# A change to a kernel

A Trainium2 kernel in Tile for eight cores. Each change is traced through the code before it is run; then its result is given, and at the end why.

## The reference

~~~python
import math
import jax, jax.numpy as jnp
from jax import lax
import numpy as np
D_MODEL = 2048
BATCH = 1
SEQ = 512
DEPTH = 1
EPS = 1e-6
MLA_HEADS = 8
QK_NOPE_DIM = 128
QK_ROPE_DIM = 64
V_HEAD_DIM = 128
QK_HEAD_DIM = QK_NOPE_DIM + QK_ROPE_DIM
Q_LORA_RANK = 512
KV_LORA_RANK = 512
MLA_WIDTH = MLA_HEADS * V_HEAD_DIM
CONV_GROUPS = 8
CONV_GROUP_DIM = 128
CONV_WIDTH = CONV_GROUPS * CONV_GROUP_DIM
MIX_WIDTH = MLA_WIDTH + CONV_WIDTH
CONV_KERNEL = 3
ROPE_THETA = 10000.0
Q_BLOCK = 128
IN_SPLITS = (Q_LORA_RANK, KV_LORA_RANK, QK_ROPE_DIM, CONV_WIDTH, CONV_WIDTH, CONV_WIDTH)
IN_WIDTH = sum(IN_SPLITS)
D_FF = 5632
kernel_name = "hymba_mla_shortconv_convffn_encoder_block"
def rmsnorm(x, g):
    xf = x.astype(jnp.float32)
    y = xf * lax.rsqrt(jnp.mean(xf * xf, axis=-1, keepdims=True) + EPS)
    return (y * g.astype(jnp.float32)).astype(x.dtype)
def conv3_centred(h, w):
    hp = jnp.pad(h, ((0, 0), (1, 1), (0, 0)))
    return hp[:, :-2] * w[0] + hp[:, 1:-1] * w[1] + hp[:, 2:] * w[2]
def rope_tables(seq, dim, dtype):
    pos = jnp.arange(seq, dtype=jnp.float32)
    inv_freq = 1.0 / (ROPE_THETA ** (jnp.arange(0, dim, 2, dtype=jnp.float32) / dim))
    ang = pos[:, None] * inv_freq[None, :]
    return jnp.cos(ang).astype(dtype), jnp.sin(ang).astype(dtype)
def apply_rope(x, cos, sin):
    half = x.shape[-1] // 2
    x1, x2 = x[..., :half], x[..., half:]
    c = cos[None, :, None, :]
    s = sin[None, :, None, :]
    return jnp.concatenate([x1 * c - x2 * s, x1 * s + x2 * c], axis=-1)
def dense_bidirectional_attention(q, k, v):
    b, s, h, dqk = q.shape
    dv = v.shape[-1]
    nb = s // Q_BLOCK
    scale = 1.0 / math.sqrt(dqk)
    qb = q.reshape(b, nb, Q_BLOCK, h, dqk).transpose(1, 0, 2, 3, 4)
    def one_block(q_blk):
        scores = jnp.einsum('bqhd,bkhd->bhqk', q_blk, k).astype(jnp.float32) * scale
        probs = jax.nn.softmax(scores, axis=-1).astype(v.dtype)
        return jnp.einsum('bhqk,bkhd->bqhd', probs, v)
    out = lax.map(one_block, qb)
    return out.transpose(1, 0, 2, 3, 4).reshape(b, s, h, dv)
def setup_float32(seed: int = 0) -> dict:
    key = jax.random.key(0)
    ks = jax.random.split(key, 20)
    f32 = jnp.float32
    def w(k, shape, fan_in):
        return jax.random.normal(k, shape, f32) * (fan_in ** -0.5)
    def gain(k, shape):
        return 1.0 + 0.02 * jax.random.normal(k, shape, f32)
    L = DEPTH
    return {
        "x": jax.random.normal(ks[0], (BATCH, SEQ, D_MODEL), f32),
        "attn_norm_g": gain(ks[1], (L, D_MODEL)),
        "w_in": w(ks[2], (L, D_MODEL, IN_WIDTH), D_MODEL),
        "q_a_norm_g": gain(ks[3], (L, Q_LORA_RANK)),
        "kv_a_norm_g": gain(ks[4], (L, KV_LORA_RANK)),
        "w_q_b": w(ks[5], (L, Q_LORA_RANK, MLA_HEADS * QK_HEAD_DIM), Q_LORA_RANK),
        "w_kv_b": w(ks[6], (L, KV_LORA_RANK, MLA_HEADS * (QK_NOPE_DIM + V_HEAD_DIM)), KV_LORA_RANK),
        "sc_conv_w": w(ks[7], (L, CONV_KERNEL, CONV_WIDTH), CONV_KERNEL),
        "out_norm_attn_g": gain(ks[8], (L, MLA_WIDTH)),
        "out_norm_conv_g": gain(ks[9], (L, CONV_WIDTH)),
        "w_o": w(ks[10], (L, MIX_WIDTH, D_MODEL), MIX_WIDTH),
        "ffn_norm_g": gain(ks[11], (L, D_MODEL)),
        "w_ffn_up": w(ks[12], (L, D_MODEL, 2 * D_FF), D_MODEL),
        "ffn_conv_w": w(ks[13], (L, CONV_KERNEL, 2 * D_FF), CONV_KERNEL),
        "ffn_conv_b": 0.01 * jax.random.normal(ks[14], (L, 2 * D_FF), f32),
        "w_ffn_down": w(ks[15], (L, D_FF, D_MODEL), D_FF),
        "final_norm_g": gain(ks[16], (D_MODEL,)),
    }
def reference_float32(x, attn_norm_g, w_in, q_a_norm_g, kv_a_norm_g, w_q_b, w_kv_b,
              sc_conv_w, out_norm_attn_g, out_norm_conv_g, w_o, ffn_norm_g,
              w_ffn_up, ffn_conv_w, ffn_conv_b, w_ffn_down, final_norm_g):
    b, s, _ = x.shape
    cos, sin = rope_tables(s, QK_ROPE_DIM, x.dtype)
    split_points = list(np.cumsum(IN_SPLITS)[:-1])
    for l in range(DEPTH):
        h = rmsnorm(x, attn_norm_g[l])
        z = h @ w_in[l]
        c_q, c_kv, k_rope, gate_b, gate_c, sc_h = jnp.split(z, split_points, axis=-1)
        q = (rmsnorm(c_q, q_a_norm_g[l]) @ w_q_b[l]).reshape(b, s, MLA_HEADS, QK_HEAD_DIM)
        q = jnp.concatenate([q[..., :QK_NOPE_DIM], apply_rope(q[..., QK_NOPE_DIM:], cos, sin)], axis=-1)
        kv = (rmsnorm(c_kv, kv_a_norm_g[l]) @ w_kv_b[l]).reshape(b, s, MLA_HEADS, QK_NOPE_DIM + V_HEAD_DIM)
        k_nope, v = kv[..., :QK_NOPE_DIM], kv[..., QK_NOPE_DIM:]
        k_pe = apply_rope(k_rope[:, :, None, :], cos, sin)
        k = jnp.concatenate([k_nope, jnp.broadcast_to(k_pe, (b, s, MLA_HEADS, QK_ROPE_DIM))], axis=-1)
        attn = dense_bidirectional_attention(q, k, v).reshape(b, s, MLA_WIDTH)
        y_conv = gate_b * conv3_centred(gate_c * sc_h, sc_conv_w[l])
        merged = jnp.concatenate([rmsnorm(attn, out_norm_attn_g[l]),
                                  rmsnorm(y_conv, out_norm_conv_g[l])], axis=-1)
        x = x + merged @ w_o[l]
        h = rmsnorm(x, ffn_norm_g[l])
        u = conv3_centred(h @ w_ffn_up[l], ffn_conv_w[l]) + ffn_conv_b[l]
        g, val = u[..., :D_FF], u[..., D_FF:]
        x = x + (jax.nn.silu(g) * val) @ w_ffn_down[l]
    return rmsnorm(x, final_norm_g)
_first_inputs = setup_float32
def setup_float32(seed=0):
    import zlib
    import numpy as np
    out = dict(_first_inputs(seed))
    spreads = {}
    factors = {'q_a_norm_g': 5.785,
     'kv_a_norm_g': 3.702,
     'out_norm_attn_g': 5.523,
     'out_norm_conv_g': 5.283,
     'ffn_norm_g': 5.075,
     'ffn_conv_b': 8.0,
     'final_norm_g': 2.907}
    for name, (base, spread) in spreads.items():
        noise = np.random.default_rng([zlib.crc32(name.encode()), seed]).standard_normal(out[name].shape)
        drawn = base * np.exp(spread * noise) if base else spread * noise
        out[name] = __import__('jax').numpy.asarray(drawn.astype(out[name].dtype))
    for name, factor in factors.items():
        out[name] = (out[name] * factor).astype(out[name].dtype)
    return out
_narrow_inputs = setup_float32
def setup_float32(seed=0):
    out = dict(_narrow_inputs(seed))
    wider = {'out_norm_attn_g': 3.41, 'out_norm_conv_g': 3.41, 'ffn_conv_b': 3.01, 'final_norm_g': 3.26}
    for name, times in wider.items():
        mean = out[name].mean()
        out[name] = (mean + times * (out[name] - mean)).astype(out[name].dtype)
    return out
_drawn_inputs = setup_float32
def setup_float32(seed=0):
    import zlib
    import numpy as np
    out = dict(_drawn_inputs(seed))
    spreads = {}
    factors = {}
    for name, (base, spread) in spreads.items():
        noise = np.random.default_rng([zlib.crc32(name.encode()), seed]).standard_normal(out[name].shape)
        drawn = base * np.exp(spread * noise) if base else spread * noise
        out[name] = __import__('jax').numpy.asarray(drawn.astype(out[name].dtype))
    for name, factor in factors.items():
        out[name] = (out[name] * factor).astype(out[name].dtype)
    return out
def setup_inputs():
    return {k: jnp.asarray(v).astype(jnp.bfloat16) for k, v in setup_float32(0).items()}
def reference(**inputs):
    out = reference_float32(**{k: v.astype(jnp.float32) for k, v in inputs.items()})
    return jax.tree.map(lambda v: v.astype(jnp.bfloat16), out)
~~~

## The kernel

This version passes the check below. Parts that the changes do not touch are left out, as marked.

~~~python
import math
import ml_dtypes
import numpy as np
from concourse import bass, mybir
BF = mybir.dt.bfloat16
F32 = mybir.dt.float32
HF = mybir.dt.float16
ACTF = mybir.ActivationFunctionType
OP = mybir.AluOpType
AX = mybir.AxisListType
PE = mybir.EngineType.PE
SP = mybir.EngineType.SP
EPS = 1e-6
S8 = ("core_a", "core_b", "hbm")
GROUPS = [list(range(8))]
NT = 4
# ... lines 17 to 29 left out
def _tables():
    pos = np.arange(512, dtype=np.float32)
# ... lines 32 to 34 left out
    rope = np.concatenate([cos, cos, -sin, sin], axis=0)
    eye = np.eye(128, dtype=np.float32)
    dup = np.zeros((128, 128), np.float32)
    for k in range(128):
        dup[k, k % 64] = 1.0
        dup[k, k % 64 + 64] = 1.0
    return np.concatenate([eye, dup], axis=1).astype(ml_dtypes.bfloat16), rope.astype(np.float16)
def kernel(tc, ins, outs):
    nc = tc.nc
    out = outs[0]
    V, A, G, T = nc.vector, nc.scalar, nc.gpsimd, nc.tensor
    x = ins["x"]
    w_in = ins["w_in"]
    def dep(later, earlier):
        tc.add_manual_dep(
            later.ins,
            earlier.ins.name,
            mybir.DependencyInfo(mybir.DependencyClass.Sync, mybir.DependencyReason.DATA),
            reason="load order",
        )
    from contextlib import ExitStack
# ... lines 56 to 62 stand in the diff
            return ps.tile(shape, dt, name=name, tag="small", bufs=2)
        tabb = cp.tile([128, 256], BF, name="tabb")
        eye = tabb[:, 0:128]
        dup = tabb[:, 128:256]
        ropet = cp.tile([128, 512], HF, name="ropet")
        rope = ropet[:]
        onesb = cp.tile([128, 128], BF, name="onesb")
# ... lines 70 to 79 stand in the diff
        uv = [cp.tile([128, 16, c], BF, name=f"uv{i}") for i, c in enumerate(UC)]
        wd = cp.tile([128, 5, 8, 256], BF, name="wd")
        wdh = cp.tile([128, 4, 256], BF, name="wdh")
        gfin = cp.tile([128, 256], BF, name="gfin")
        r3 = [cp.tile([128, 8, 516], BF, name=f"r3{h}") for h in range(2)]
        x2 = cp.tile([128, NT, 256], F32, name="x2")
        r2b = cp.tile([128, 512], F32, name="r2b")
        p1 = tc.sbuf_pool(name="p1", bufs=1)
        q1 = p1.__enter__()
        xT = [q1.tile([128, 8, 512], BF, name=f"xT{i}") for i in range(2)]
        rC = q1.tile([128, 8, 66], BF, name="rC")
        xra = q1.tile([64, 8, 256], BF, name="xra")
        xr = q1.tile([128, NT, 256], BF, name="xr")
        xo2 = q1.tile([64, 2048], BF, name="xo2")
        wg = [q1.tile([128, 16, 128], BF, name=f"wg{i}") for i in range(2)]
        wq = q1.tile([128, 4, 256], BF, name="wq")
        wkv = q1.tile([128, 4, 256], BF, name="wkv")
        payx = [q1.tile([128, 512], BF, name=f"payx{i}") for i in range(2)]
        payc = q1.tile([128, 66], BF, name="payc")
        pay1 = q1.tile([128, 512], HF, name="pay1")
        r1 = q1.tile([128, 8, 512], HF, name="r1")
        pays = q1.tile([128, 8], BF, name="pays")
        rs = q1.tile([128, 8, 8], BF, name="rs")
        payk = q1.tile([128, 64], HF, name="payk")
        rk = q1.tile([128, 8, 64], HF, name="rk")
        payy = [q1.tile([128, 260], BF, name=f"payy{h}") for h in range(2)]
        ry = [q1.tile([128, 8, 260], BF, name=f"ry{h}") for h in range(2)]
        payo = [q1.tile([128, 260], BF, name=f"payo{h}") for h in range(2)]
        ro = [q1.tile([128, 8, 260], BF, name=f"ro{h}") for h in range(2)]
        pay3 = [q1.tile([128, 516], BF, name=f"pay3{h}") for h in range(2)]
        rx2 = q1.tile([128, 512], F32, name="rx2")
        rx4 = q1.tile([128, NT], F32, name="rx4")
        gcol = q1.tile([128, 1], F32, name="gcol")
        ropeo = q1.tile([128, 64], F32, name="ropeo")
        roperx = q1.tile([128, 64], F32, name="roperx")
        csq = q1.tile([128, 512], BF, name="csq", tag="csq")
        qa_ = q1
        xo = qa_.tile([128, 1024], BF, name="xo", tag="xo")
        wc = qa_.tile([128, 16, 128], BF, name="wc", tag="wc")
        wkr = qa_.tile([128, 16, 128], BF, name="wkr", tag="wkr")
        sqj = qa_.tile([128, 1024], BF, name="sqj", tag="sqj")
        tab_np, rope_np = _tables()
        tab_d = nc.inline_tensor(tab_np, name="tabs")
        rope_d = nc.inline_tensor(rope_np, name="ropes")
        for h in range(2):
            nc.sync.dma_start(out=xo[64 * h:64 * h + 64, :], in_=x[0, :, h * 1024:(h + 1) * 1024])
        A.dma_start(out=tabb[:], in_=tab_d[:, :])
        A.dma_start(out=garow[:], in_=ins["attn_norm_g"][0].rearrange("(k p) -> k p", p=128))
        spid = nc.sync.partition_id()
        gpid = nc.gpsimd.partition_id()
        def win(off):
            return w_in[0, :, bass.ds(spid * 128 + off, 128)].rearrange("(k p) c -> p k c", p=128)
# ... lines 132 to 142 stand in the diff
        cc = es.enter_context(ExitStack())
        c1 = cc.enter_context(tc.collective(replica_groups=GROUPS, shared_outs=[b[:] for b in shared], sems=13))
        def hilo(dst, src, n):
            V.tensor_copy(dst[:, 0:n], src)
            return V.tensor_tensor(dst[:, n:2 * n], src, dst[:, 0:n], OP.subtract)
        def sumr(dst, rcv, n):
            V.tensor_reduce(dst, rcv.rearrange("p r (s t) -> p t r s", s=2), AX.XY, OP.add)
        def bcast(coll, i, dst, src, pat):
            inc = coll.remote_dma_broadcast_einops(dst[:], src[:], remote_sem=coll.sems[i], repeat=pat)
            coll.wait_inc(coll.sems[i], inc, acquire=[dst[:]])
            return coll.last_trigger
        P2 = "R p f -> S p R f"
        def rsqrt(dst, src):
            G.tensor_tensor(dst, src, mhalf[0:src.shape[0], 0:src.shape[-1]], OP.pow)
        def bc(name, r, dst, pool):
            hl = pool.tile([128, 2 * NT], BF, name=f"hl_{name}")
            hilo(hl[:], r, NT)
            for t in range(NT):
                for s in range(2):
                    T.matmul(dst[:, t * 128:(t + 1) * 128], hl[:, s * NT + t:s * NT + t + 1].to_broadcast([128, 128]), eye,
                             start=(s == 0), stop=(s == 1))
        pg = small("pg", [128, 16], BF)
# ... lines 165 to 178 left out
        ssx = q1.tile([128, 1], F32, name="ssx")
        A.activation(sqj[:], xo[:], ACTF.Square, accum_out=ssx[:])
        sxh = q1.tile([128, 2], BF, name="sxh")
        hilo(sxh[:], ssx[:], 1)
        pss = small("pss", [128, 1])
        for s in range(2):
            T.matmul(pss[:], dup, sxh[:, s:s + 1], start=(s == 0), stop=(s == 1))
        mse = q1.tile([128, 1], F32, name="mse")
        V.tensor_scalar(mse[:], pss[:], 1.0 / 2048, EPS, OP.mult, OP.add)
        rxo = q1.tile([128, 1], F32, name="rxo")
        rsqrt(rxo[:], mse[:])
        V.tensor_copy(payc[:, 64:65], rxo[:])
        V.tensor_copy(payc[:, 65:66], rxo[:])
        prx = small("prx", [128, 64])
        T.matmul(prx[:], payc[0:64, 64:65].to_broadcast([64, 128]), eye[0:64, 0:64], start=True, stop=True)
        lastx = V.tensor_copy(payc[:, 0:64], prx[:])
        bcast(c1, 0, rC, payc, P2)
        rxb = rC[:, :, 0:64]
        pv = small("pv", [128, 15], BF)
        T.transpose(pv[:], vrow[:], eye[0:15, 0:15])
        V.tensor_copy(vec[:], pv[:])
# ... lines 200 to 205 stand in the diff
            return xT[b // 4][:, :, c0:c0 + 64]
# ... lines 207 to 267 stand in the diff
        A.copy(qn[:], pqn[:])
        pqa = acc("pqa")
# ... lines 270 to 314 stand in the diff
            T.matmul(ss[:], qa[:, c], rk[:].rearrange("p r c -> p (r c)"), start=False, stop=True)
            V.tensor_reduce(mx[:, t:t + 1], ss[:], AX.X, OP.max)
# ... lines 317 to 388 stand in the diff
            nn = sums_ap.shape[2] // 2
            tmp = qb.tile([128, nn], F32, name=f"st_{tag}")
            sumr(tmp[:], sums_ap, nn)
            V.tensor_scalar(tmp[:], tmp[:], 1.0 / n, EPS, OP.mult, OP.add)
            rsqrt(dst, tmp[:])
        xc = qb.tile([128, NT, 256], F32, name="xc")
# ... lines 395 to 435 stand in the diff
                in_=w_dn[0].rearrange("(r q) c -> q r c", q=704)[j * 128:(j + 1) * 128])
        for half in range(2):
            nc.sync.dma_start(
                out=wdh[64 * half:64 * half + 64, :, :],
# ... lines 440 to 453 stand in the diff
        ar = [q2.tile([128, 8, 512], BF, name=f"ar{j}") for j in range(6)]
        r4 = [q2.tile([128, 8, 260], BF, name=f"r4{t}") for t in range(NT)]
        av = [q2.tile([128, 512], BF, name=f"av{j}") for j in range(6)]
        pay4 = [q2.tile([128, 260], BF, name=f"pay4{t}") for t in range(NT)]
        c2 = es.enter_context(tc.collective(
            replica_groups=GROUPS, shared_outs=[b[:] for b in ar + r4], sems=10))
        prs = [q2.tile([128, 514], BF, name=f"prs{i}") for i in range(3)]
        for i in range(3):
# ... lines 462 to 516 stand in the diff
            o = pd[t // 2][:, (t % 2) * 256:(t % 2) * 256 + 256]
            if j < 5:
                T.matmul(o, ar[j][:, r, t * 128:(t + 1) * 128], wd[:, j, r, :], start=first, stop=last,
                         skip_group_check=True)
# ... lines 521 to 530 stand in the diff
            s3 = q2.tile([128, 256], BF, name=f"s3{t}", tag="s3", bufs=2)
            s4 = q2.tile([128, 1], F32, name=f"s4{t}")
            A.activation(s3[:], x3[:], ACTF.Square, accum_out=s4[:])
            V.tensor_tensor(pay4[t][:, 0:256], x3[:], gfin[:], OP.mult)
            hilo(pay4[t][:, 256:258], s4[:], 1)
            V.memset(pay4[t][:, 258:260], 0.0)
            bcast(c2, 6 + t, r4[t], pay4[t], P2)
            st = q2.tile([128, 1], F32, name=f"fs{t}")
            sumr(st[:], r4[t][:, :, 256:258], 1)
            V.tensor_scalar(st[:], st[:], 1.0 / 2048, EPS, OP.mult, OP.add)
            rf = q2.tile([128, 1], F32, name=f"rf{t}")
            G.tensor_tensor(rf[:], st[:], mhalf[:, 0:1], OP.pow)
            ot = q2.tile([128, 8, 256], BF, name=f"ot{t}", tag="ot", bufs=2)
            V.tensor_scalar(ot[:], r4[t][:, :, 0:256], rf[:], None, OP.mult)
            nc.sync.dma_start(out=out[0, t * 128:(t + 1) * 128, :], in_=ot[:].rearrange("p r c -> p (r c)"))
~~~

## The check

Each version is built for the chip and then run in the instruction-level simulator with its race detector on. The run must end, and the outputs must be finite and agree with the reference within bounds. A version can fail by a data race, a semaphore race, a deadlock, NaN or inf, wrong values, a read of memory that it has not written, or a refusal by the build. The simulator fills memory that was never written with NaN and refuses most reads of bytes that still belong to an earlier tile. Tile gives a tile its slot at its first write; tiles of one tag take their slots in the order in which the code first writes them, while other ready work may be reordered; a deadlock over slots is found when the kernel is built.

## Change 1, to the kernel above

~~~diff
--- before.py
+++ after.py
@@ -56,7 +56,7 @@
     with ExitStack() as es:
         cp = es.enter_context(tc.sbuf_pool(name="cp", bufs=1))
         ps = es.enter_context(tc.psum_pool(name="ps", bufs=1))
-        es.enter_context(tc.manual_schedule(engines={PE, SP}))
+        es.enter_context(tc.manual_schedule(engines={PE, SP, mybir.EngineType.Activation, mybir.EngineType.DVE, mybir.EngineType.Pool}))
         def acc(name, dt=F32, n=512):
             return ps.tile([128, n], dt, name=name, tag="acc", bufs=6)
         def small(name, shape, dt=F32):
@@ -70,10 +70,12 @@
         mhalf = cp.tile([128, 8], F32, name="mhalf")
         garow = cp.tile([16, 128], BF, name="garow")
         vrow = cp.tile([15, 128], BF, name="vrow")
-        urow = cp.tile([44, 128], BF, name="urow")
+        urow = cp.tile([8, 640], BF, name="urow")
+        mrow = cp.tile([4, 128], BF, name="mrow")
         ga = cp.tile([128, 16], F32, name="ga")
         vec = cp.tile([128, 15], F32, name="vec")
         uvec = cp.tile([128, 44], F32, name="uvec")
+        um = uvec[:, 40:44]
         wo = cp.tile([128, 16, 256], BF, name="wo")
         UC = (256, 448)
         ug = [cp.tile([128, 16, c], BF, name=f"ug{i}") for i, c in enumerate(UC)]
@@ -132,11 +134,19 @@
         nc.sync.dma_start(out=wc[:], in_=win(0))
         A.dma_start(out=vrow[0:4, :], in_=ins["q_a_norm_g"][0].rearrange("(k p) -> k p", p=128))
         A.dma_start(out=vrow[4:8, :], in_=ins["kv_a_norm_g"][0].rearrange("(k p) -> k p", p=128))
-        A.dma_start(out=ropet[:], in_=rope_d[:, :])
-        A.dma_start(out=vrow[8:9, :], in_=ins["out_norm_attn_g"][:, :])
-        A.dma_start(out=vrow[9:10, :], in_=ins["out_norm_conv_g"][:, :])
-        A.dma_start(out=vrow[10:12, :], in_=ins["ffn_norm_g"][0].rearrange("(k p) -> k p", p=128))
-        A.dma_start(out=vrow[12:15, :], in_=ins["sc_conv_w"][0])
+        nc.sync.dma_start(out=ropet[:], in_=rope_d[:, :])
+        nc.sync.dma_start(out=vrow[8:9, :], in_=ins["out_norm_attn_g"][:, :])
+        nc.sync.dma_start(out=vrow[9:10, :], in_=ins["out_norm_conv_g"][:, :])
+        nc.sync.dma_start(out=vrow[10:12, :], in_=ins["ffn_norm_g"][0].rearrange("(k p) -> k p", p=128))
+        nc.sync.dma_start(out=vrow[12:15, :], in_=ins["sc_conv_w"][0])
+        cw = ins["ffn_conv_w"][0].rearrange("t (h c) -> t h c", h=2)
+        cb = ins["ffn_conv_b"][0].rearrange("(h c) -> h c", h=2)
+        for tap in range(4):
+            src = cw[tap] if tap < 3 else cb
+            nc.sync.dma_start(out=urow[2 * tap:2 * tap + 2, :], in_=src[:, bass.ds(spid * 704, 640)])
+        for h in range(2):
+            nc.sync.dma_start(out=mrow[0:3, 64 * h:64 * h + 64], in_=cw[:, h, bass.ds(spid * 704 + 640, 64)])
+            nc.sync.dma_start(out=mrow[3:4, 64 * h:64 * h + 64], in_=cb[h:h + 1, bass.ds(spid * 704 + 640, 64)])
         V.memset(onesb[:], 1.0)
         V.memset(mhalf[:], -0.5)
         shared = [xT[0], xT[1], rC, r1, rs, rk, ry[0], ry[1], ro[0], ro[1], r3[0], r3[1], xra]
@@ -200,6 +210,10 @@
         goa, goc, gf = vec[:, 8:9], vec[:, 9:10], vec[:, 10:12]
         scw = vec[:, 12:15]
         G.tensor_copy(gcol[:], vec[:, bass.ds(gpid, 1)])
+        pw = small("pw", [128, 256])
+        for i in range(18):
+            T.matmul(pw[:], eye, tabb[:], start=True, stop=True, skip_group_check=True)
+        V.tensor_copy(mse[:], pw[:, 0:1])
         def xk(k):
             h, b = divmod(k, 8)
             c0 = (h * 4 + b % 4) * 64
@@ -207,61 +221,85 @@
         KORD = [0, 1, 2, 3, 8, 9, 10, 11, 4, 5, 6, 7, 12, 13, 14, 15]
         d = nc.sync.dma_start(out=wkv[:], in_=ins["w_kv_b"][0].rearrange("(k p) c -> p k c", p=128))
         dep(d, lastx)
-        nc.sync.dma_start(out=wq[:, :, 0:192], in_=ins["w_q_b"][0].rearrange("(k p) c -> p k c", p=128))
+        nc.sync.dma_start(out=wkr[:, :, 0:64], in_=w_in[0, :, 1024:1088].rearrange("(k p) c -> p k c", p=128))
+        for hh in range(2):
+            V.tensor_copy(rx4[64 * hh:64 * hh + 64, :], rC[64 * hh:64 * hh + 64, hh:8:2, 64])
         pc = acc("pc")
         for n, k in enumerate(KORD):
             T.matmul(pc[:], wc[:, k, :], xk(k), start=(n == 0), stop=(n == 15))
         pc3 = pc[:].rearrange("p (r t) -> p r t", r=8)
-        lastc = V.scalar_tensor_tensor(pay1[:].rearrange("p (r t) -> p r t", r=8), pc3, gcol[:], rxb, OP.mult, OP.mult)
+        A.activation(csq[:], pc[:], ACTF.Square)
+        V.scalar_tensor_tensor(pay1[:].rearrange("p (r t) -> p r t", r=8), pc3, gcol[:], rxb, OP.mult, OP.mult)
         bcast(c1, 1, r1, pay1, P2)
-        A.activation(csq[:], pc[:], ACTF.Square)
-        for hh in range(2):
-            V.tensor_copy(rx4[64 * hh:64 * hh + 64, :], rC[64 * hh:64 * hh + 64, hh:8:2, 64])
         pcs = small("pcs", [128, NT])
         for t in range(NT):
             T.matmul(pcs[:, t:t + 1], csq[:, t * 128:(t + 1) * 128], onesb[:, 0:1], start=True, stop=True)
         scs = q1.tile([128, NT], F32, name="scs")
         V.tensor_tensor(scs[:], pcs[:], rx4[:], OP.mult)
         V.tensor_tensor(scs[:], scs[:], rx4[:], OP.mult)
-        hilo(pays[:], scs[:], NT)
+        lasts = hilo(pays[:], scs[:], NT)
         bcast(c1, 2, rs, pays, P2)
-        d = nc.sync.dma_start(out=wkr[:, :, 0:64], in_=w_in[0, :, 1024:1088].rearrange("(k p) c -> p k c", p=128))
-        dep(d, lastc)
-        nc.sync.dma_start(out=wg[0][:], in_=win(1088 + 1024))
+        d = nc.sync.dma_start(out=wq[:, :, 0:192], in_=ins["w_q_b"][0].rearrange("(k p) c -> p k c", p=128))
+        dep(d, lasts)
+        G.tensor_copy(ropeo[:], ropet[:, bass.ds(gpid * 64, 64)])
+        V.tensor_tensor(roperx[:], ropeo[:], payc[:, 0:64], OP.mult)
+        V.tensor_copy(wkr[:, :, 64:96], wkr[:, :, 32:64])
+        V.tensor_copy(wkr[:, :, 96:128], wkr[:, :, 0:32])
+        pk = small("pk", [128, 64])
+        for k in range(16):
+            h, b = divmod(k, 8)
+            c0 = (h * 4 + b % 4) * 64
+            T.matmul(pk[:], wkr[:, k, :], payx[b // 4][:, c0:c0 + 64], start=(k == 0), stop=(k == 15))
+        kro = q1.tile([128, 64], HF, name="kro")
+        V.tensor_tensor(kro[:], pk[:], roperx[:], OP.mult)
+        pk2 = small("pk2", [128, 64])
+        T.matmul(pk2[:], dup, kro[:], start=True, stop=True)
+        lastk = V.tensor_copy(payk[:], pk2[:])
+        bcast(c1, 3, rk, payk, P2)
+        G.tensor_tensor(rx2[:].rearrange("p (r t) -> p r t", r=8), rxb, rxb, OP.mult)
+        d = nc.sync.dma_start(out=wg[0][:], in_=win(1088 + 1024))
+        dep(d, lastk)
         nc.sync.dma_start(out=wg[1][:], in_=win(1088 + 2048))
         wg.append(q1.tile([128, 16, 128], BF, name="wg2", tag="wc"))
         nc.sync.dma_start(out=wg[2][:], in_=win(1088))
         nc.sync.dma_start(out=xo2[:], in_=x[0, :, :])
-        G.tensor_copy(wq[:, :, 192:224], wq[:, :, 160:192])
-        G.tensor_copy(wq[:, :, 224:256], wq[:, :, 128:160])
-        G.tensor_copy(wkr[:, :, 64:96], wkr[:, :, 32:64])
-        G.tensor_copy(wkr[:, :, 96:128], wkr[:, :, 0:32])
-        G.tensor_copy(ropeo[:], ropet[:, bass.ds(gpid * 64, 64)])
-        V.tensor_tensor(roperx[:], ropeo[:], payc[:, 0:64], OP.mult)
         pz = {}
-        def conv_mm(i):
-            pz[i] = acc(f"pz{i}")
-            for n, k in enumerate(KORD):
+        def conv_mm(i, n0=0, n1=16):
+            if i not in pz:
+                pz[i] = acc(f"pz{i}")
+            for n in range(n0, n1):
+                k = KORD[n]
                 T.matmul(pz[i][:], wg[i][:, k, :], xk(k), start=(n == 0), stop=(n == 15))
-        def pz3(i):
-            return pz[i][:].rearrange("p (r t) -> p r t", r=8)
         qb = q1
-        qn = qb.tile([128, 512], HF, name="qn")
+        qn = qb.tile([128, 512], HF, name="qn", tag="qn")
         qa = qb.tile([128, 512], HF, name="qa")
         kn = qb.tile([128, 512], HF, name="kn")
         vv = qb.tile([128, NT, 128], BF, name="vv")
+        ssq = qb.tile([128, 2, NT], F32, name="ssq")
+        ssq8 = ssq[:].rearrange("p a b -> p (a b)")
+        rqk = qb.tile([128, 2, NT], F32, name="rqk")
+        rqs = qb.tile([128, NT], F32, name="rqs")
+        rkv = rqk[:, 1, :]
         pkn = acc("pkn")
         for k in range(4):
             T.matmul(pkn[:], wkv[:, k, 0:128], r1[:, 4 + k, :], start=(k == 0), stop=(k == 3))
-        ssq = qb.tile([128, 2, NT], F32, name="ssq")
         for i in range(2):
             sumr(ssq[:, i, :], rs[:, 4 * i:4 * i + 4, :], NT)
-        ssq8 = ssq[:].rearrange("p a b -> p (a b)")
         V.tensor_scalar(ssq8, ssq8, 1.0 / 512, EPS, OP.mult, OP.add)
-        rqk = qb.tile([128, 2, NT], F32, name="rqk")
         rsqrt(rqk[:].rearrange("p a b -> p (a b)"), ssq8)
-        rqs = qb.tile([128, NT], F32, name="rqs")
-        rkv = rqk[:, 1, :]
+        pvv = acc("pvv")
+        for t in range(NT):
+            for k in range(4):
+                T.matmul(pvv[:, t * 128:(t + 1) * 128], r1[:, 4 + k, t * 128:(t + 1) * 128], wkv[:, k, 128:256],
+                         start=(k == 0), stop=(k == 3))
+        prkv = acc("prkv")
+        bc("rkv", rkv, prkv, qb)
+        V.tensor_scalar(rqs[:], rqk[:, 0, :], 1.0 / math.sqrt(192.0), None, OP.mult)
+        rkvb = qb.tile([128, 512], F32, name="rkvb", tag="rkvb")
+        A.copy(rkvb[:], prkv[:])
+        V.tensor_copy(wq[:, :, 192:224], wq[:, :, 160:192])
+        V.tensor_copy(wq[:, :, 224:256], wq[:, :, 128:160])
+        V.tensor_tensor(kn[:], pkn[:], rkvb[:], OP.mult)
         pqn = acc("pqn")
         for k in range(4):
             T.matmul(pqn[:], wq[:, k, 0:128], r1[:, k, :], start=(k == 0), stop=(k == 3))
@@ -270,45 +308,22 @@
         for k in range(4):
             T.matmul(pqa[:], wq[:, k, 128:256], r1[:, k, :], start=(k == 0), stop=(k == 3))
         V.tensor_tensor(qa[:], pqa[:], rope, OP.mult)
-        prkv = acc("prkv")
-        bc("rkv", rkv, prkv, qb)
-        rkvb = qb.tile([128, 512], F32, name="rkvb", tag="rkvb")
-        A.copy(rkvb[:], prkv[:])
-        V.tensor_tensor(kn[:], pkn[:], rkvb[:], OP.mult)
-        V.tensor_scalar(rqs[:], rqk[:, 0, :], 1.0 / math.sqrt(192.0), None, OP.mult)
-        pvv = acc("pvv")
-        for t in range(NT):
-            for k in range(4):
-                T.matmul(pvv[:, t * 128:(t + 1) * 128], r1[:, 4 + k, t * 128:(t + 1) * 128], wkv[:, k, 128:256],
-                         start=(k == 0), stop=(k == 3))
         for t in range(NT):
             A.activation(vv[:, t, :], pvv[:, t * 128:(t + 1) * 128], ACTF.Copy, scale=rkv[:, t:t + 1])
-        pk = small("pk", [128, 64])
-        for k in range(16):
-            h, b = divmod(k, 8)
-            c0 = (h * 4 + b % 4) * 64
-            T.matmul(pk[:], wkr[:, k, :], payx[b // 4][:, c0:c0 + 64], start=(k == 0), stop=(k == 15))
-        kro = qa_.tile([128, 64], HF, name="kro")
-        V.tensor_tensor(kro[:], pk[:], roperx[:], OP.mult)
-        pk2 = small("pk2", [128, 64])
-        T.matmul(pk2[:], dup, kro[:], start=True, stop=True)
-        V.tensor_copy(payk[:], pk2[:])
-        bcast(c1, 3, rk, payk, P2)
-        G.tensor_tensor(rx2[:].rearrange("p (r t) -> p r t", r=8), rxb, rxb, OP.mult)
         inc = c1.remote_dma_broadcast_einops(xra[:], xo2[:], remote_sem=c1.sems[12], rearrange="R p (S c) -> S p R c")
         c1.wait_inc(c1.sems[12], inc, acquire=[xra[:]])
-        for hh in range(2):
-            G.tensor_copy(xr[64 * hh:64 * hh + 64, :, :], xra[:, hh:8:2, :])
-        conv_mm(0)
-        zs0 = qb.tile([128, 512], F32, name="zs0", tag="rkvb")
-        V.tensor_tensor(zs0[:], pz[0][:], rx2[:], OP.mult)
+        w_up = ins["w_ffn_up"]
+        def wup(base, c0, n):
+            return w_up[0, :, bass.ds(spid * 704 + base + c0, n)].rearrange("(k p) c -> p k c", p=128)
+        nc.sync.dma_start(out=wo[:], in_=ins["w_o"][0].rearrange("(k p) c -> p k c", p=128))
+        nc.sync.dma_start(out=ug[0][:], in_=wup(0, 0, 256))
         mx = qb.tile([128, NT], F32, name="mx")
         nb = qb.tile([128, NT], F32, name="nb")
         sm = qb.tile([128, NT], F32, name="sm")
         ri = qb.tile([128, NT], F32, name="ri")
         pr = [qb.tile([128, 512], BF, name=f"pr{t}") for t in range(NT)]
         pT = qb.tile([128, NT, 512], BF, name="pT", tag="wkr")
-        for t in range(NT):
+        def soft_a(t):
             ss = acc(f"ss{t}")
             c = slice(t * 128, (t + 1) * 128)
             T.matmul(ss[:], qn[:, c], kn[:], start=True, stop=False)
@@ -317,72 +332,83 @@
             V.scalar_tensor_tensor(nb[:, t:t + 1], mx[:, t:t + 1], -1.0, rqs[:, t:t + 1], OP.mult, OP.mult)
             A.activation(pr[t][:], ss[:], ACTF.Exp, bias=nb[:, t:t + 1], scale=rqs[:, t:t + 1],
                          accum_out=sm[:, t:t + 1])
+        def soft_b(t):
             V.reciprocal(ri[:, t:t + 1], sm[:, t:t + 1])
             V.tensor_scalar(pr[t][:], pr[t][:], ri[:, t:t + 1], None, OP.mult)
+        soft_a(0)
+        soft_a(1)
+        soft_b(0)
+        soft_a(2)
+        soft_b(1)
+        soft_a(3)
+        soft_b(2)
+        soft_b(3)
+        zs0 = qb.tile([128, 512], F32, name="zs0", tag="rkvb")
+        tp = qb.tile([128, 514], BF, name="tp")
+        cu = qb.tile([128, 512], F32, name="cu")
+        osq = qb.tile([128, 512], BF, name="osq")
+        conv_mm(0)
+        V.tensor_tensor(zs0[:], pz[0][:], rx2[:], OP.mult)
         conv_mm(1)
-        tp = qb.tile([128, 514], BF, name="tp")
         V.memset(tp[:, 0:1], 0.0)
         V.memset(tp[:, 513:514], 0.0)
-        cu = qb.tile([128, 512], F32, name="cu")
         V.tensor_tensor(tp[:, 1:513], pz[1][:], zs0[:], OP.mult)
-        A.activation(cu[:], tp[:, 1:513], ACTF.Copy, scale=scw[:, 1:2])
-        V.scalar_tensor_tensor(cu[:], tp[:, 0:512], scw[:, 0:1], cu[:], OP.mult, OP.add)
-        V.scalar_tensor_tensor(cu[:], tp[:, 2:514], scw[:, 2:3], cu[:], OP.mult, OP.add)
-        G.tensor_tensor(cu[:].rearrange("p (r t) -> p r t", r=8), cu[:].rearrange("p (r t) -> p r t", r=8), rxb, OP.mult)
-        osq = qb.tile([128, 512], BF, name="osq")
-        def pv_half(h):
-            for t in (2 * h, 2 * h + 1):
-                pp = acc("pp", BF, 512)
-                for k in range(NT):
-                    T.transpose(pp[:, k * 128:(k + 1) * 128], pr[t][:, k * 128:(k + 1) * 128], eye)
-                A.copy(pT[:, :, t * 128:(t + 1) * 128], pp[:].rearrange("p (k c) -> p k c", k=NT))
+        def pv_t(t):
+            pp = acc("pp", BF, 512)
+            for k in range(NT):
+                T.transpose(pp[:, k * 128:(k + 1) * 128], pr[t][:, k * 128:(k + 1) * 128], eye)
+            A.copy(pT[:, :, t * 128:(t + 1) * 128], pp[:].rearrange("p (k c) -> p k c", k=NT))
+        def pv_a(h):
             po = acc("po", F32, 256)
             hs = slice(h * 256, (h + 1) * 256)
             for k in range(NT):
                 T.matmul(po[:], vv[:, k, :], pT[:, k, hs], start=(k == 0), stop=(k == NT - 1))
             A.activation(osq[:, hs], po[:], ACTF.Square)
             V.tensor_scalar(payo[h][:, 0:256], po[:], goa, None, OP.mult)
+        def pv_b(h):
             pos = small("pos", [128, 2])
             for j in range(2):
                 t = 2 * h + j
                 T.matmul(pos[:, j:j + 1], osq[:, t * 128:(t + 1) * 128], onesb[:, 0:1], start=True, stop=True)
-            hilo(payo[h][:, 256:260], pos[:], 2)
+            last = hilo(payo[h][:, 256:260], pos[:], 2)
             bcast(c1, 4 + h, ro[h], payo[h], P2)
-        pv_half(0)
-        conv_mm(2)
-        pv_half(1)
+            return last
+        pv_t(0)
+        pv_t(1)
+        conv_mm(2, 0, 4)
+        pv_a(0)
+        A.activation(cu[:], tp[:, 1:513], ACTF.Copy, scale=scw[:, 1:2])
+        pv_t(2)
+        pv_t(3)
+        conv_mm(2, 4, 8)
+        lasto = pv_b(0)
+        d = nc.sync.dma_start(out=uv[0][:], in_=wup(5632, 0, 256))
+        dep(d, lasto)
+        V.scalar_tensor_tensor(cu[:], tp[:, 0:512], scw[:, 0:1], cu[:], OP.mult, OP.add)
+        V.scalar_tensor_tensor(cu[:], tp[:, 2:514], scw[:, 2:3], cu[:], OP.mult, OP.add)
+        cu3 = cu[:].rearrange("p (r t) -> p r t", r=8)
+        G.tensor_tensor(cu3, cu3, rxb, OP.mult)
+        pv_a(1)
+        conv_mm(2, 8, 12)
+        pv_b(1)
+        conv_mm(2, 12, 16)
+        for hh in range(2):
+            G.tensor_copy(xr[64 * hh:64 * hh + 64, :, :], xra[:, hh:8:2, :])
         yv = qb.tile([128, 512], BF, name="yv", tag="csq")
-        ysq = qb.tile([128, 512], BF, name="ysq")
+        ysq = qb.tile([128, 512], BF, name="ysq", tag="qn")
         for h in range(2):
             hs = slice(h * 256, (h + 1) * 256)
             V.tensor_tensor(yv[:, hs], pz[2][:, hs], cu[:, hs], OP.mult)
             A.activation(ysq[:, hs], yv[:, hs], ACTF.Square)
             V.tensor_scalar(payy[h][:, 0:256], yv[:, hs], goc, None, OP.mult)
+        def y_b(h):
             pys = small("pys", [128, 2])
             for j in range(2):
                 t = 2 * h + j
                 T.matmul(pys[:, j:j + 1], ysq[:, t * 128:(t + 1) * 128], onesb[:, 0:1], start=True, stop=True)
-            lasty = hilo(payy[h][:, 256:260], pys[:], 2)
+            last = hilo(payy[h][:, 256:260], pys[:], 2)
             bcast(c1, 6 + h, ry[h], payy[h], P2)
-        nc.sync.dma_start(out=wo[:], in_=ins["w_o"][0].rearrange("(k p) c -> p k c", p=128))
-        w_up = ins["w_ffn_up"]
-        def wup(base, c0, n):
-            return w_up[0, :, bass.ds(spid * 704 + base + c0, n)].rearrange("(k p) c -> p k c", p=128)
-        nc.sync.dma_start(out=ug[0][:], in_=wup(0, 0, 256))
-        d = nc.sync.dma_start(out=uv[0][:], in_=wup(5632, 0, 256))
-        dep(d, lasty)
-        for kind, (name, nrow) in enumerate((("ffn_conv_w", 3), ("ffn_conv_b", 1))):
-            src = ins[name][0] if nrow == 3 else ins[name][:, :]
-            for half in range(2):
-                for tap in range(nrow):
-                    r0 = (3 * kind + tap) * 11 + 5 * half
-                    nc.sync.dma_start(
-                        out=urow[r0:r0 + 5, :],
-                        in_=src[tap, bass.ds(spid * 704 + 5632 * half, 640)].rearrange("(j c) -> j c", c=128))
-                    r1_ = (3 * kind + tap) * 11 + 10
-                    nc.sync.dma_start(
-                        out=urow[r1_:r1_ + 1, 64 * half:64 * half + 64],
-                        in_=src[tap:tap + 1, bass.ds(spid * 704 + 5632 * half + 640, 64)])
+            return last
         ra = qb.tile([128, NT], F32, name="ra")
         rc = qb.tile([128, NT], F32, name="rc")
         def stat(dst, sums_ap, n, tag):
@@ -395,41 +421,69 @@
         x2h = qb.tile([128, NT, 256], BF, name="x2h", tag="sqj")
         ss2 = qb.tile([128, NT], F32, name="ss2")
         sj2 = qb.tile([128, 256], BF, name="sj2")
-        for h in range(2):
-            h2 = slice(2 * h, 2 * h + 2)
-            stat(ra[:, h2], ro[h][:, :, 256:260], 1024, f"ra{h}")
-            pat = acc(f"pat{h}")
-            for j in range(2):
-                t = 2 * h + j
-                o = pat[:, j * 256:(j + 1) * 256]
-                for k in range(8):
-                    T.matmul(o, ro[h][:, k, j * 128:(j + 1) * 128], wo[:, k, :], start=(k == 0), stop=(k == 7))
-                V.scalar_tensor_tensor(xc[:, t, :], o, ra[:, t:t + 1], xr[:, t, :], OP.mult, OP.add)
-            stat(rc[:, h2], ry[h][:, :, 256:260], 1024, f"rc{h}")
-            pcv = acc(f"pcv{h}")
-            for j in range(2):
-                t = 2 * h + j
-                o = pcv[:, j * 256:(j + 1) * 256]
-                for k in range(8):
-                    T.matmul(o, ry[h][:, k, j * 128:(j + 1) * 128], wo[:, 8 + k, :], start=(k == 0), stop=(k == 7))
-                V.scalar_tensor_tensor(x2h[:, t, :], o, rc[:, t:t + 1], xc[:, t, :], OP.mult, OP.add)
-                A.activation(sj2[:], x2h[:, t, :], ACTF.Square, accum_out=ss2[:, t:t + 1])
-            p2 = acc("p2", BF, 512)
+        pat, pcv = {}, {}
+        def attn_stat(h):
+            stat(ra[:, 2 * h:2 * h + 2], ro[h][:, :, 256:260], 1024, f"ra{h}")
+        def conv_stat(h):
+            stat(rc[:, 2 * h:2 * h + 2], ry[h][:, :, 256:260], 1024, f"rc{h}")
+        def attn_wo(t):
+            h, j = divmod(t, 2)
+            if j == 0:
+                pat[h] = acc(f"pat{h}")
+            o = pat[h][:, j * 256:(j + 1) * 256]
+            for k in range(8):
+                T.matmul(o, ro[h][:, k, j * 128:(j + 1) * 128], wo[:, k, :], start=(k == 0), stop=(k == 7))
+            V.scalar_tensor_tensor(xc[:, t, :], o, ra[:, t:t + 1], xr[:, t, :], OP.mult, OP.add)
+        def conv_wo(t):
+            h, j = divmod(t, 2)
+            if j == 0:
+                pcv[h] = acc(f"pcv{h}")
+            o = pcv[h][:, j * 256:(j + 1) * 256]
+            for k in range(8):
+                T.matmul(o, ry[h][:, k, j * 128:(j + 1) * 128], wo[:, 8 + k, :], start=(k == 0), stop=(k == 7))
+            V.scalar_tensor_tensor(x2h[:, t, :], o, rc[:, t:t + 1], xc[:, t, :], OP.mult, OP.add)
+            A.activation(sj2[:], x2h[:, t, :], ACTF.Square, accum_out=ss2[:, t:t + 1])
+        p2 = {}
+        def x2_tr(t):
+            h, j = divmod(t, 2)
+            if j == 0:
+                p2[h] = acc(f"p2{h}", BF, 512)
             for f in range(2):
-                for j in range(2):
-                    t = 2 * h + j
-                    T.transpose(p2[:, f * 256 + j * 128:f * 256 + j * 128 + 128], x2h[:, t, f * 128:(f + 1) * 128], eye)
-            for f in range(2):
-                A.activation(pay3[h][:, f * 256:(f + 1) * 256], p2[:, f * 256:(f + 1) * 256], ACTF.Copy, scale=gf[:, f:f + 1])
-            last3 = hilo(pay3[h][:, 512:516], ss2[:, 2 * h:2 * h + 2], 2)
+                T.transpose(p2[h][:, f * 256 + j * 128:f * 256 + j * 128 + 128], x2h[:, t, f * 128:(f + 1) * 128], eye)
+        def x2_send(h):
+            A.activation(pay3[h][:, 0:256], p2[h][:, 0:256], ACTF.Copy, scale=gf[:, 0:1])
+            V.tensor_scalar(pay3[h][:, 256:512], p2[h][:, 256:512], gf[:, 1:2], None, OP.mult)
+            last = hilo(pay3[h][:, 512:516], ss2[:, 2 * h:2 * h + 2], 2)
             bcast(c1, 8 + h, r3[h], pay3[h], P2)
             for j in range(2):
                 t = 2 * h + j
-                V.scalar_tensor_tensor(x2[:, t, :], pcv[:, j * 256:(j + 1) * 256], rc[:, t:t + 1], xc[:, t, :], OP.mult, OP.add)
+                V.scalar_tensor_tensor(x2[:, t, :], pcv[h][:, j * 256:(j + 1) * 256], rc[:, t:t + 1], xc[:, t, :], OP.mult, OP.add)
+            return last
+        attn_stat(0)
+        y_b(0)
+        lasty = y_b(1)
+        d = nc.sync.dma_start(out=ug[1][:], in_=wup(0, 256, 448))
+        dep(d, lasty)
+        attn_wo(0)
+        attn_wo(1)
+        attn_stat(1)
+        attn_wo(2)
+        conv_stat(0)
+        conv_wo(0)
+        conv_wo(1)
+        x2_tr(0)
+        conv_stat(1)
+        attn_wo(3)
+        x2_tr(1)
+        x2_send(0)
+        conv_wo(2)
+        conv_wo(3)
+        x2_tr(2)
+        x2_tr(3)
+        last3 = x2_send(1)
         w_dn = ins["w_ffn_down"]
-        d = nc.sync.dma_start(out=ug[1][:], in_=wup(0, 256, 448))
+        d = nc.sync.dma_start(out=uv[1][:], in_=wup(5632, 256, 448))
         dep(d, last3)
-        nc.sync.dma_start(out=uv[1][:], in_=wup(5632, 256, 448))
         for j in range(5):
             nc.sync.dma_start(
                 out=wd[:, j, :, :],
@@ -440,14 +494,28 @@
                 in_=w_dn[0].rearrange("(m h q) c -> h q m c", h=2, q=704)[half, 640:704])
         nc.sync.dma_start(out=gfin[:], in_=ins["final_norm_g"][:].unsqueeze(0).to_broadcast([128, 256]))
         pu = small("pu", [128, 44], BF)
-        T.transpose(pu[:], urow[:], eye[0:44, 0:44])
+        for j in range(5):
+            T.transpose(pu[:, 8 * j:8 * j + 8], urow[:, j * 128:(j + 1) * 128], eye[0:8, 0:8])
+        T.transpose(pu[:, 40:44], mrow[:], eye[0:4, 0:4])
         V.tensor_copy(uvec[:], pu[:])
-        r2 = qb.tile([128, NT], F32, name="r2")
-        for h in range(2):
-            stat(r2[:, 2 * h:2 * h + 2], r3[h][:, :, 512:516], 2048, f"r2{h}")
+        r2 = cp.tile([128, NT], F32, name="r2")
+        r2hl = cp.tile([128, 8], BF, name="r2hl")
         pr2 = acc("pr2")
-        bc("r2", r2[:], pr2, cp)
-        A.copy(r2b[:], pr2[:])
+        def r2_stat(h):
+            h2 = slice(2 * h, 2 * h + 2)
+            tmp = cp.tile([128, 2], F32, name=f"st_r2{h}")
+            sumr(tmp[:], r3[h][:, :, 512:516], 2)
+            V.tensor_scalar(tmp[:], tmp[:], 1.0 / 2048, EPS, OP.mult, OP.add)
+            rsqrt(r2[:, h2], tmp[:])
+            hilo(r2hl[:, 4 * h:4 * h + 4], r2[:, h2], 2)
+        def r2_bc(h):
+            for j in range(2):
+                t = 2 * h + j
+                for s in range(2):
+                    c = 4 * h + 2 * s + j
+                    T.matmul(pr2[:, t * 128:(t + 1) * 128], r2hl[:, c:c + 1].to_broadcast([128, 128]), eye,
+                             start=(s == 0), stop=(s == 1))
+            A.copy(r2b[:, h * 256:(h + 1) * 256], pr2[:, h * 256:(h + 1) * 256])
         cc.close()
         p1.__exit__(None, None, None)
         q2 = es.enter_context(tc.sbuf_pool(name="p2", bufs=1, reuse_waits="tile"))
@@ -462,55 +530,77 @@
             V.memset(prs[i][:, 0:1], 0.0)
             V.memset(prs[i][:, 513:514], 0.0)
         cnt = [0]
-        def up_mm(j, gate):
-            pu_ = acc(f"pu{j}{int(gate)}")
+        def up_mm(j, gate, halves=(0, 1)):
+            if (j, gate) not in pus:
+                pus[(j, gate)] = acc(f"pu{j}{int(gate)}")
+            pu_ = pus[(j, gate)]
             if j < 5:
                 w = (ug if gate else uv)[0 if j < 2 else 1]
                 c0 = (j if j < 2 else j - 2) * 128
-                parts = [(0, 128, w, c0, 128)]
             else:
-                parts = [(0, 64, ug[1], 384, 64), (64, 128, uv[1], 384, 64)]
-            for h in range(2):
+                w, c0 = wmix, 0
+            for h in halves:
                 for k in range(16):
-                    if j < 5:
-                        T.matmul(pu_[:, h * 256:(h + 1) * 256], w[:, k, c0:c0 + 128], r3[h][:, k // 2, (k % 2) * 256:(k % 2) * 256 + 256],
-                                 start=(k == 0), stop=(k == 15))
-                    else:
-                        T.matmul(pu_[:, h * 256:(h + 1) * 256], wmix[:, k, :], r3[h][:, k // 2, (k % 2) * 256:(k % 2) * 256 + 256],
-                                 start=(k == 0), stop=(k == 15))
+                    T.matmul(pu_[:, h * 256:(h + 1) * 256], w[:, k, c0:c0 + 128], r3[h][:, k // 2, (k % 2) * 256:(k % 2) * 256 + 256],
+                             start=(k == 0), stop=(k == 15))
             return pu_
+        pus = {}
         wmix = q2.tile([128, 16, 128], BF, name="wmix")
-        G.tensor_copy(wmix[:, :, 0:64], ug[1][:, :, 384:448])
-        G.tensor_copy(wmix[:, :, 64:128], uv[1][:, :, 384:448])
-        def up_ew(pu_, vidx, name):
+        def up_ew(pu_, w0, w1, w2, bb, name):
             p = prs[cnt[0] % 3]
             cnt[0] += 1
             u = q2.tile([128, 512], F32, name=f"u_{name}", tag="u", bufs=4)
             V.tensor_tensor(p[:, 1:513], pu_[:], r2b[:], OP.mult)
-            A.activation(u[:], p[:, 1:513], ACTF.Identity, scale=uvec[:, 11 + vidx:12 + vidx],
-                         bias=uvec[:, 33 + vidx:34 + vidx])
-            V.scalar_tensor_tensor(u[:], p[:, 0:512], uvec[:, vidx:vidx + 1], u[:], OP.mult, OP.add)
-            V.scalar_tensor_tensor(u[:], p[:, 2:514], uvec[:, 22 + vidx:23 + vidx], u[:], OP.mult, OP.add)
+            A.activation(u[:], p[:, 1:513], ACTF.Identity, scale=w1, bias=bb)
+            V.scalar_tensor_tensor(u[:], p[:, 0:512], w0, u[:], OP.mult, OP.add)
+            V.scalar_tensor_tensor(u[:], p[:, 2:514], w2, u[:], OP.mult, OP.add)
             return u
         def silu(dst, src):
             A.activation(dst, src, ACTF.Silu)
         sg = {}
-        for js in ((0, 1), (2, 3), (4,)):
-            for j in js:
-                u = up_ew(up_mm(j, True), j, f"g{j}")
-                s = q2.tile([128, 512], BF, name=f"sg{j}", tag="sg", bufs=3)
-                silu(s[:], u[:])
-                sg[j] = s
-            for j in js:
-                u = up_ew(up_mm(j, False), 5 + j, f"v{j}")
-                V.tensor_tensor(av[j][:], u[:], sg[j][:], OP.mult)
-                bcast(c2, j, ar[j], av[j], P2)
-        u = up_ew(up_mm(5, True), 10, "m")
+        def taps(j, half):
+            return [uvec[:, 8 * j + 2 * q + half:8 * j + 2 * q + half + 1] for q in range(4)]
+        def gate_ew(j):
+            u = up_ew(pus[(j, True)], *taps(j, 0), f"g{j}")
+            s = q2.tile([128, 512], BF, name=f"sg{j}", tag="sg", bufs=3)
+            silu(s[:], u[:])
+            sg[j] = s
+        def val_ew(j):
+            u = up_ew(pus[(j, False)], *taps(j, 1), f"v{j}")
+            V.tensor_tensor(av[j][:], u[:], sg[j][:], OP.mult)
+            bcast(c2, j, ar[j], av[j], P2)
+        r2_stat(0)
+        up_mm(0, True, (0,))
+        up_mm(1, True, (0,))
+        r2_bc(0)
+        r2_stat(1)
+        up_mm(0, True, (1,))
+        r2_bc(1)
+        gate_ew(0)
+        up_mm(1, True, (1,))
+        gate_ew(1)
+        for j in (0, 1):
+            up_mm(j, False)
+            val_ew(j)
+        G.tensor_copy(wmix[:, :, 0:64], ug[1][:, :, 384:448])
+        G.tensor_copy(wmix[:, :, 64:128], uv[1][:, :, 384:448])
+        for j in (2, 3):
+            up_mm(j, True)
+            gate_ew(j)
+        for j in (2, 3):
+            up_mm(j, False)
+            val_ew(j)
+        up_mm(5, True)
+        u = up_ew(pus[(5, True)], um[:, 0:1], um[:, 1:2], um[:, 2:3], um[:, 3:4], "m")
         s = q2.tile([128, 512], BF, name="sg5", tag="sg", bufs=3)
         silu(s[64:128, :], u[0:64, :])
         V.tensor_tensor(av[5][64:128, :], u[64:128, :], s[64:128, :], OP.mult)
         inc = c2.remote_dma_broadcast_einops(ar[5][64:128], av[5][64:128], remote_sem=c2.sems[5], repeat=P2)
         c2.wait_inc(c2.sems[5], inc, acquire=[ar[5][64:128]])
+        up_mm(4, True)
+        gate_ew(4)
+        up_mm(4, False)
+        val_ew(4)
         G.tensor_copy(ar[5][0:64, 1:8:2, :], ar[5][64:128, 0:8:2, :])
         pd = [acc(f"pd{h}") for h in range(2)]
         def dn(t, j, r, first, last):
@@ -521,10 +611,17 @@
             else:
                 T.matmul(o, ar[5][:, 2 * r + 1, t * 128:(t + 1) * 128], wdh[:, r, :], start=first, stop=last,
                          skip_group_check=True)
+        started = set()
+        def dn_j(t, j, last=False):
+            for r in range(8 if j < 5 else 4):
+                dn(t, j, r, t not in started, last and r == (7 if j < 5 else 3))
+                started.add(t)
+        for j in (0, 1):
+            for t in range(NT):
+                dn_j(t, j)
         for t in range(NT):
-            for j in range(6):
-                for r in range(8 if j < 5 else 4):
-                    dn(t, j, r, j == 0 and r == 0, j == 5 and r == 3)
+            for j in (2, 3, 5, 4):
+                dn_j(t, j, j == 4)
             o = pd[t // 2][:, (t % 2) * 256:(t % 2) * 256 + 256]
             x3 = q2.tile([128, 256], F32, name=f"x3{t}", tag="x3", bufs=2)
             V.tensor_tensor(x3[:], o, x2[:, t, :], OP.add)
~~~

### Trace

**Step 1. Hunks in order.**
- `manual_schedule` gains Activation, DVE and Pool, so five engines keep code order.
- `urow` becomes [8, 640]; `mrow` [4, 128] and the view `um = uvec[:, 40:44]` are new.
- The load of `ropet` and those of rows 8 to 14 of `vrow` move to SP; the tap and bias loads move to the start.
- `pw` (tag "small") gets 18 matmuls and is copied to `mse`.
- Attention front: `wq` and `wkr` loads swap, the `pk` block and broadcast 3 move up, `pvv` and `prkv` move.
- Softmax is split into `soft_a`/`soft_b`, `conv_mm` takes ranges, `pv_half` becomes `pv_t`/`pv_a`/`pv_b`, and `ysq` takes tag "qn".
- Output projection is split by token tile: `pat`, `pcv` and `p2` become dicts.
- `pu` is filled by six transposes; `r2` is done by halves in `pr2`.
- Up projection: `pus`, `taps`, j=5 before j=4, `wmix` built later.
- Down projection: loops over `pd[0]`, `pd[1]` are reordered, with a `started` set.

**Step 2. Does the new tap layout index correctly?** Row `2 * tap + half` of `urow` holds 640 values. Transpose j writes `pu[:, 8 * j:8 * j + 8]`, and `taps(j, half)` reads column `8*j + 2*q + half`. For j=0, half 1 the columns are 1, 3, 5, 7: three taps and the bias. For j=4, half 0 they are 32, 34, 36, 38. `mrow` rows 0 to 2 are taps and row 3 is bias, with half h in columns 64h to 64h+63, matching `wmix`. All 8×640 and 4×128 elements are loaded before the transposes. Each transpose has unit step and an even count (8 or 4). The layout is right.

**Step 3. Is `mse` damaged by the warm-up?** `V.tensor_copy(mse[:], pw[:, 0:1])` comes after `rsqrt(rxo[:], mse[:])`, and no printed later line reads `mse`. Tile orders the overwrite after the Pool read. `pw` is 1 KiB per partition in one bank, and its 256 columns are fully written. Harmless.

**Step 4. Do the moved front blocks read written bytes?** `roperx` needs `ropeo`, copied one line above; `wkr[:, :, 64:128]` is filled before the `pk` loop; `rx4` reads `rC` after broadcast 0 has acquired it. `wq[:, :, 192:256]` is filled before `pqa`. `rk` is acquired at broadcast 3, before `soft_a`. VectorE replaces Pool on SBUF copies whose input and output both span all partitions. All legal.

**Step 5. Can the fixed orders deadlock over "acc" (six slots)?** From pc on, first writes run pc, pkn, pvv, prkv, pqn, pqa: six. ss0 then needs one free slot, and pc's readers precede it. By ss1 pkn too is already read, by the `kn` product. By ss2 so is pvv, read by the `vv` activations before `soft_a(0)`. Then pz0, pz1, two pp, pz2, po0: `pz[2]` stays open through pp, pp and po1, while the others drain at once. In the projection pat0, pat1, pcv0, p20, pcv1, p21 are live together at most: exactly six. Their earlier holders are read before, pz2 included, by the `yv` products. In the up phase pu0T, pu1T, pr2, pu0F and pu1F fit. No wait points forward.

**Step 6. SBUF tags and SP order.** `pT` takes the slot of `wkr` after `pk`; `ysq` takes the slot of `qn` after the fourth score matmul; `zs0` follows `rkvb`. "sg" has three slots: sg2 and sg3 are used in `val_ew` before sg5 and sg4 need more. SP waits on `lastx`, `lasts`, `lastk`, `lasto`, `lasty`, `last3` in that order, and each needs only earlier loads; `wo` is queued before `lasto`. How the collective issues its waits is not printed in this part, so nothing is rested on it. No cycle shows.

**Step 7. Does interleaving break accumulation before the down projection?** `conv_mm(2, 0, 4)`, then 4 to 8 and so on, sets start only at n=0, alone in its bank; the matmuls between go to other slots. In `pat[0]`, `attn_wo(0)` runs all eight k before `attn_wo(1)` starts the other half. `attn_wo(3)` starts in `pat[1]` after `attn_wo(2)` has ended. `up_mm(0, True, (0,))` completes sixteen k before half 1 starts. `r2_bc` closes each two-matmul group at once. Clearing bits leaves finished data in place, so all these survive.

**Step 8. Does the down projection keep the same rule?** The target is `o = pd[t // 2][:, (t % 2) * 256:...]`: t=0 has columns 0:256 and t=1 has 256:512 of one 2 KiB bank, on all four quadrants. By the Trainium skill's PSUM page a first matmul of a group clears the written-bits, not the data, of the whole bank in the quadrants it writes; a later matmul without that flag overwrites where the bit is clear.

The removed loop ran every j for t=0 before t=1 started. The new one is
`for j in (0, 1): for t in range(NT): dn_j(t, j)`, with start given by `t not in started`.

- j=0, t=0: r=0 start=True clears the bank and writes 0:256; r=1..7 add. Bits 0:256 are set.
- j=0, t=1: r=0 start=True clears the whole bank, bits 0:256 included, and sets only 256:512; r=1..7 add.
- j=0, t=2 and t=3: the same in `pd[1]`.
- j=1, t=0: `started` holds 0, so start=False at r=0. Bits 0:256 are clear, so the matmul overwrites the j=0 sum. r=1..7 add.
- j=1, t=1: bits 256:512 are still set, so it adds properly.

**Step 9. Does anything restore the lost part?** The final loop `for j in (2, 3, 5, 4)` passes start=False everywhere, as all four t are in `started`; it adds onto j=1 only. No memset or reseed touches `pd`. `skip_group_check=True` stands on the matmuls, so an open-group check is asked to be skipped. `x3 = o + x2` then lacks, for t=0 and t=2, the j=0 block: 8 ranks × 128 = 1024 of 5632 hidden channels.

**Step 10. How large is it?** About 18 percent of the FFN sum, for 256 of 512 tokens. The FFN gain is scaled by about 5, so the FFN output is not small beside the residual. Every value stays finite, since overwriting puts down good products.

**Step 11. Remaining places.** `ar[5][0:64, 1:8:2]` is filled before the dn reads of `2 * r + 1`. `wmix` is complete before `up_mm(5, True)`. `r2hl` columns 4h+2s+j match `hilo` of width 2. `pus = {}` precedes the first call. These close.

**Step 12. Weighing.** The bank-wide clear in `pd` is certain on every schedule, because TensorE writes in issue order and PE keeps code order. No earlier race, stall or refusal was found. Forecast: the run ends with finite but wrong outputs for token tiles 0 and 2.

Verdict before the run: it gives wrong values (chance of passing: 4 in 100).

### Result

The version gave wrong values.

~~~text
AssertionError: relative error 2.902502e-01 > 2e-2
assert 0.2902502463441476 < 0.02
~~~

## Trying a fix

Steps 8 and 9 found this fault: the relative error 2.902502e-01 against the bound 2e-2 comes from the j=0 sums lost for t=0 and t=2. A repair must give each bank of `pd` one start only, keeping the new interleaved order.

~~~diff
--- before.py
+++ after.py
@@ -615,6 +615,6 @@
         def dn_j(t, j, last=False):
             for r in range(8 if j < 5 else 4):
-                dn(t, j, r, t not in started, last and r == (7 if j < 5 else 3))
-                started.add(t)
+                dn(t, j, r, t // 2 not in started, last and r == (7 if j < 5 else 3))
+                started.add(t // 2)
         for j in (0, 1):
             for t in range(NT):
~~~

The first matmul of t=0 or t=2 clears its bank. That of t=1 or t=3 then finds its own columns' bits clear and overwrites, leaving the neighbour's bits set, so every later j adds. The halves are disjoint columns and PE keeps code order. The risks are a refusal of an unstarted first write, though `skip_group_check=True` is already there, and a smaller numerical fault hidden by the large error. No slot or byte is added. Chance of passing: 90 in 100.

The patched version passed the check.

The run confirms that one start per bank restores all the sums, with the new loops kept; the patched version was not run on a chip. This cures the fault: it adds no order and gives up no overlap and no part of the change. The printed code shows no other place to mend. "A repair must give each bank of `pd` one start only" is too strong: on trn2 zeroing `pd` first and starting no group, or a bank per group, would also do.

## Why change 1 failed

The rule is from the Trainium skill's page on PSUM, measured on trn2: a start clears the written-bits of the whole bank in the quadrants written, and a matmul without start overwrites where a bit is clear. A chip would be harmed too. Before the change the same halves were safe, because every j of one t ended before the next t started, so the clear met only finished data.

The trace in hindsight. The forecast was right, and by the real cause. Step 8 decided it, and step 9, that nothing reseeds `pd`, holds; its 1024 of 5632 channels recounts. The patched version keeps the rest of the change and passes, so under the simulator no fault shows in what steps 2 to 7 and 11 looked at: tap columns, slots of "acc", SP order and the other interleaved groups. Step 6 left the collective's own waits open; that part, too, ended without a hang. Step 5 overcounts the projection: in code order the reads of `pat[0]` end before `pat[1]` is first written, and those of `pat[1]`, `pcv[0]` and `p2[0]` before `pcv[1]` is, so at most three of the six tiles are live together. Its finding that the slots suffice stands.

To carry over. When a loop over accumulation groups is reordered so that one group opens before another has ended, check whether the two share a PSUM bank and quadrant: the later group's start matmul clears the earlier group's written-bits, and the earlier group's next matmul overwrites its sum.
